# A change to a kernel

A Trainium2 kernel in raw Bass. Each change is traced through the code before it is run; then its result is given, and at the end why.

## The inputs

From the reference program:

~~~python
D_MODEL = 1024
BATCH = 1
SEQ = 1024
DEPTH = 1
DEC_BATCH = 8
DEC_SEQ = 1
PAST_LEN = 8192
PAGE_SIZE = 128
CONV_W = D_MODEL // 2
CONV_K = 3
GLA_HEADS = 4
GLA_V = D_MODEL // 2
GLA_K = GLA_V // 2
GLA_DK = GLA_K // GLA_HEADS
GLA_DV = GLA_V // GLA_HEADS
GLA_RANK = 16
GLA_TAU = 16.0
GLA_CHUNK = 64
MIX_W = CONV_W + GLA_V
IN_COLS = 3 * CONV_W + 2 * GLA_K + 2 * GLA_V + GLA_RANK
IN_SPLITS = (CONV_W, 2 * CONV_W, 3 * CONV_W, 3 * CONV_W + GLA_K, 3 * CONV_W + 2 * GLA_K,
             3 * CONV_W + 2 * GLA_K + GLA_V, 3 * CONV_W + 2 * GLA_K + 2 * GLA_V)
N_MEM = 256
MEM_HEADS = 4
MEM_DH = D_MODEL // MEM_HEADS
N_GROUPS = 4
EXP_PER_GROUP = 4
N_EXPERTS = N_GROUPS * EXP_PER_GROUP
TOP_K_INNER = 2
EXPERT_FF = 256
EPS = 1e-6
kernel_name = "hymba_conv_gla_hiermoe_step"
~~~

The reference program's inputs, by name, type and shape:

~~~text
x_prompt: float32 [1, 1024, 1024]
x_sample: float32 [8, 1, 1024]
state_conv: float32 [1, 8, 2, 512]
state_gla: float32 [1, 8, 4, 64, 128]
cache_mem_k: float32 [1, 8, 256, 4, 256]
cache_mem_v: float32 [1, 8, 256, 4, 256]
mem_prompt: float32 [1, 256, 1024]
norm_mix: float32 [1, 1024]
w_in: float32 [1, 1024, 3088]
conv_w: float32 [1, 3, 512]
gla_gate_up: float32 [1, 16, 256]
gla_gate_b: float32 [1, 256]
gla_out_norm: float32 [1, 512]
w_out: float32 [1, 1024, 1024]
norm_mem: float32 [1, 1024]
w_q: float32 [1, 1024, 1024]
w_k: float32 [1, 1024, 1024]
w_v: float32 [1, 1024, 1024]
w_o: float32 [1, 1024, 1024]
norm_ffn: float32 [1, 1024]
router_group: float32 [1, 1024, 4]
router_group_b: float32 [1, 4]
router_expert: float32 [1, 4, 1024, 4]
router_expert_b: float32 [1, 4, 4]
w_gate: float32 [1, 16, 1024, 256]
w_up: float32 [1, 16, 1024, 256]
w_down: float32 [1, 16, 256, 1024]
norm_final: float32 [1024]
~~~

## The kernel

This version passes the check below. Parts that the changes do not touch are left out, as marked.

~~~python
from contextlib import ExitStack
import concourse.bass as bass
from concourse import mybir
F32 = mybir.dt.float32
F32R = mybir.dt.float32r
BF16 = mybir.dt.bfloat16
I32 = mybir.dt.int32
U32 = mybir.dt.uint32
ALU = mybir.AluOpType
ACT = mybir.ActivationFunctionType
AX = mybir.AxisListType
P = 128
def build(nc, x_prompt, x_sample, state_conv, state_gla, cache_mem_k, cache_mem_v, mem_prompt,
# ... lines 14 to 17 left out
    D = x_prompt.shape[2]
    KB = D // P
    SEQ = x_prompt.shape[1]
    DB = x_sample.shape[0]
    NT = SEQ // P
    TILES = NT + 1
    COLS = SEQ + DB
# ... lines 25 to 29 left out
    QB = HEADS * DK // P
# ... lines 31 to 33 left out
    MEM = mem_prompt.shape[1]
    MB = MEM // P
    MH, DH = 4, D // 4
    NG, EG = 4, 4
    NE = NG * EG
    FF = w_gate.shape[3]
    EPS = 1e-6
    STEPS = 2 * COLS // P + NE
    NSLOT = STEPS * P
    LEAST = COLS // P
    PAD = 1 << 14
    WR = 3
    rows = [P] * NT + [DB]
# ... lines 47 to 51 left out
    def add(kind, i, w, c0, n=P):
# ... lines 53 to 140 left out
    with ctx:
        def sb(name, shape, dt=F32):
            return ctx.enter_context(nc.sbuf_tensor(name, shape, dt))
# ... lines 144 to 147 left out
        def dram(name, shape, dt=F32):
            return nc.dram_tensor(name, shape, dt, kind="Internal").ap()
        d_mkT = dram("d_mkT", [P, KB * MEM])
        d_x1 = dram("d_x1", [COLS, D])
# ... lines 152 to 158 stand in the diff
        w_lo = sb("w_lo", [P, 2, KB, P], F32R)
        RAW = 3
        sizes = dict(feat=KB * COLS, vtm=TILES * VB * P, qk=2 * QB * COLS, zb=QB * COLS, tmp=4 * (COLS + 2),
                     qe=QB * SEQ, raw=RAW * KB * P, S=4 * QB * DV)
        base, tot = {}, 0
# ... lines 164 to 166 left out
        arena = sb("arena", [P, tot])
        def region(k, off=0, n=None, parts=P):
            n = sizes[k] - off if n is None else n
            assert off + n <= sizes[k], (k, off, n)
            return arena[0:parts, base[k] + off:base[k] + off + n]
        ident = sb("ident", [P, P])
        ones = sb("ones", [P, P])
# ... lines 174 to 182 left out
        stT = sb("stT", [P, CB, 2 * DB])
        epsb = sb("epsb", [P, 1])
# ... lines 185 to 191 stand in the diff
        adec = sb("adec", [P, QB, DB])
        L = sb("L", [P, TILES, 20])
        raw = region("raw").rearrange("p (s k n) -> p s k n", s=RAW, k=KB)
        feat = region("feat").rearrange("p (k n) -> p k n", k=KB)
        vtm = region("vtm").rearrange("p (t n) -> p t n", t=TILES)
# ... lines 197 to 200 left out
        S = region("S").rearrange("p (s k v) -> p s k v", s=4, k=QB)
        gain = region("qe", 0, D)
        TW = COLS + 2
        tmp = [region("tmp", i * TW, TW) for i in range(4)]
        xb = [region("tmp", i * TW, D) for i in range(2)]
        hb = [region("tmp", (2 + i) * TW, D) for i in range(2)]
        lrT = region("qk", 3 * COLS, COLS, 16)
        TW = COLS + 2
# ... lines 209 to 211 left out
        sel_a = region("qe", D, DB * P, DB).rearrange("q (b p) -> q b p", b=DB)
        qs = region("S", 0, D, DB)
        cache = [region("tmp", i * MB * D, MB * D).rearrange("p (m d) -> p m d", m=MB) for i in range(2)]
# ... lines 215 to 220 stand in the diff
        grt = region("tmp", 3 * TW + HEADS * P, HEADS * P)
        kdt = [region("tmp", i * QB * P, QB * P) for i in range(2)]
        pT = region("qk", 0, MH * MB * HT).rearrange("p (e n) -> p e n", e=MH * MB)
        pr = [region("zb", i * MH * MEM, MH * MEM).rearrange("p (h m) -> p h m", h=MH) for i in range(2)]
        h3T = [region("zb", i * D, D).rearrange("p (k n) -> p k n", k=KB) for i in range(2)]
        G = [pb("G0", [P, 3, 512]), pb("G1", [P, 3, 512])]
        T = pb("T", [P, 2, 512])
# ... lines 228 to 245 stand in the diff
        x_in = [s["x_in0"], s["x_in1"]]
        N_CONST = 0
        x_out = [s["x_out0"], s["x_out1"]]
        h_out = [s["h_out0"], s["h_out1"]]
        def wait_x_out(eng, j):
            eng.wait_ge(x_out[j % 2], 16 * len([i for i in range(TILES, j + 1) if i % 2 == j % 2]))
        def wait_h_out(eng, j):
            eng.wait_ge(h_out[j % 2], 16 * len([i for i in range(2 * TILES, j + 1) if i % 2 == j % 2]))
# ... lines 254 to 262 left out
            def link(ins):
                count[0] += 1
                ins.then_inc(sm, 1)
                eng.wait_ge(sm, count[0])
# ... lines 267 to 272 left out
        yrows = [y_prompt[0, t * P:(t + 1) * P, :] for t in range(NT)] + [y_sample[:, 0, :]]
        def drows(d, t):
            return d[t * P:t * P + rows[t], :]
# ... lines 276 to 296 left out
        def take(n):
            nonlocal_o[0] += n
            return arena[:, nonlocal_o[0] - n:nonlocal_o[0]]
# ... lines 300 to 318 left out
        ohg, oh1, oh2 = (t3(take(TILES * NG), TILES) for _ in range(3))
        esel, e2, ww, ee = (t3(take(TILES * EG), TILES) for _ in range(4))
        cj = take(NG)
# ... lines 322 to 329 stand in the diff
        tci = sb("tci", [P, NE], I32)
        tab_off = sb("tab_off", [P, STEPS], I32)
        tab_need = sb("tab_need", [P, STEPS], I32)
# ... lines 333 to 339 stand in the diff
        cst = sb("cst", [P, TILES, 4])
        GU = [G[0][:, 0, :], G[1][:, 0, :]]
# ... lines 342 to 351 stand in the diff
        def sp_moe(sp):
            def load_expert(e):
                wv = arena[:, (e % WR) * WSZ:(e % WR + 1) * WSZ]
                gu = wv[:, 0:KB * 2 * FF].rearrange("p (k a f) -> p k a f", k=KB, a=2)
                sp.dma_start(gu[:, :, 0, :], w_gate[0, e].rearrange("(k p) f -> p k f", p=P)).then_inc(wt_in[e % WR], 16)
                sp.dma_start(gu[:, :, 1, :], w_up[0, e].rearrange("(k p) f -> p k f", p=P)).then_inc(wt_in[e % WR], 16)
                sp.dma_start(wv[:, KB * 2 * FF:].rearrange("p (k d) -> p k d", k=FF // P),
                             w_down[0, e].rearrange("(k p) d -> p k d", p=P)).then_inc(wt_in[e % WR], 16)
# ... lines 360 to 373 stand in the diff
                if e + 1 < NE:
                    arrived(e + 1)
                if e + WR < NE:
# ... lines 377 to 380 left out
            rows_out = sp.value_load(tab_last[0:1, 1:2], min_val=16 * LEAST, max_val=8 * STEPS)
            sp.wait_ge(s["moe_done"], steps_done)
            sp.wait_ge(s["y_out0"], rows_out)
# ... lines 384 to 414 stand in the diff
            pool.wait_ge(s["xg_z"], 1)
            def gather(t):
                if t >= 2:
                    pool.wait_ge(s["tx_done"], t - 1)
                pool.indirect_dma_start(out=xg[t % 2], out_offset=None, in_=d_h3,
                                        in_offset=bass.IndirectOffsetOnAxis(ap=tidx[:, t:t + 1].bitcast(U32), axis=0),
                                        bounds_check=COLS - 1, oob_is_err=False).then_inc(s[f"xg_in{t % 2}"], 16)
            def scatter(t):
                pool.wait_ge(s["y_rdy"], t + 1)
                pool.indirect_dma_start(out=d_y, out_offset=bass.IndirectOffsetOnAxis(ap=ridx[:, t:t + 1].bitcast(U32), axis=0),
                                        in_=yb[t % 2], in_offset=None, bounds_check=2 * COLS - 1,
                                        oob_is_err=False).then_inc(s[f"y_out{t % 2}"], 16)
# ... lines 427 to 442 left out
        def pe_moe(pe):
# ... lines 444 to 451 stand in the diff
                pe.wait_ge(s[f"xg_in{b}"], n_in)
# ... lines 453 to 507 left out
        def act_moe(act):
# ... lines 509 to 512 left out
            def rows_in(b, n):
                act.wait_ge(s["tx_done"], n)
                act.copy(hT[b], XT[:, :, :].rearrange("p a (k n) -> p (a k) n", n=P)).then_inc(s["hT_rdy"], 1)
            def gate(b, n):
                act.wait_ge(s["gu_done"], n)
                act.activation(sg[b], GU[b][:, 0:FF], ACT.Silu).then_inc(s["sg_done"], 1)
            def hidden(b, n):
                act.wait_ge(s["ht_done"], n)
                act.copy(hidT[b], HTp).then_inc(s["hidT_rdy"], 1)
            rows_in(0, 1)
            act.wait_ge(s["r_tab"], 1)
# ... lines 524 to 535 left out
            gate(1, last)
            hidden(1, last)
# ... lines 538 to 546 stand in the diff
            link = links["dve"]
            v = nc.vector
# ... lines 549 to 555 stand in the diff
            link(v.memset(valid, 1.0))
            link(v.memset(valid[:, NT:TILES], 0.0))
            link(v.memset(valid[0:DB, NT:TILES], 1.0))
            link(v.memset(tmask, 1.0))
# ... lines 560 to 565 stand in the diff
            def first_max(vals, mx, oh):
                link(v.reduce_max(mx, vals, AX.X))
                link(v.tensor_tensor(oh, vals, bc(mx.unsqueeze(2), [P, TILES, NG]), ALU.is_equal))
# ... lines 569 to 572 left out
            v.tensor_tensor(ee, gl, bc(gmx.unsqueeze(2), [P, TILES, NG]), ALU.subtract).then_inc(s["r_ge"], 1)
# ... lines 574 to 580 left out
            v.tensor_tensor(dlt, m2, m1, ALU.subtract).then_inc(s["r_d"], 1)
# ... lines 582 to 586 left out
            v.tensor_tensor(M, OH1, OH2, ALU.add).then_inc(s["r_M"], 1)
            dve.wait_ge(s["r_gexp"], 1)
            link(v.reduce_sum(gsm, ee, AX.X))
            dve.wait_ge(s["r_dexp"], 1)
# ... lines 591 to 594 left out
            dve.wait_ge(s["r_rank"], 1)
# ... lines 596 to 605 left out
            link(v.tensor_tensor(slotA, T[:, 0, 0:NTE].rearrange("p (t e) -> p t e", t=TILES),
                                 incE.rearrange("p (e t) -> p t e", t=TILES), ALU.add))
            link(v.tensor_tensor(slotA, slotA, bc(tbase.unsqueeze(1), [P, TILES, NE]), ALU.add))
# ... lines 609 to 618 stand in the diff
            link(v.tensor_scalar(tab_need[:, :], est, 1.0, None, ALU.add))
            link(v.tensor_copy(em3, est))
            for j in range(WR, NE, WR):
# ... lines 622 to 625 left out
            link(v.tensor_single_scalar(tab_pairs[:, :], tab_pairs[:, :], 1, ALU.logical_shift_right))
            link(v.tensor_scalar(tab_last[:, 0:1], tab_pairs[:, :], 2.0, 1.0, ALU.mult, ALU.add))
            link(v.tensor_scalar(tab_last[:, 1:2], tab_pairs[:, :], 16.0, None, ALU.mult))
# ... lines 629 to 638 stand in the diff
            def product(b, n, used):
                dve.wait_ge(s["sg_done"], n)
                if used is not None:
                    dve.wait_ge(s["ht_done"], used)
                v.tensor_tensor(hid[b], GU[b][:, FF:2 * FF], sg[b], ALU.mult).then_inc(s["hid_done"], 1)
# ... lines 644 to 659 left out
                        out_rows(1 - b, t + 1, 16 * it)
            last = 2 * pairs
# ... lines 662 to 680 stand in the diff
            link_raw = [0]
            def load_block(n):
                w, c0, width = blocks[n]
                if n >= RAW:
                    sp.wait_ge(s["split_done"], n - RAW + 1)
# ... lines 686 to 717 left out
            for what, i in order:
# ... lines 719 to 762 left out
                elif what == "sq":
# ... lines 764 to 766 left out
                    sp.dma_start(region("vtm", 0, KB * MEM), d_mkT).then_inc(s["mk_in"], 16)
# ... lines 768 to 773 left out
                    for b in range(DB):
                        if b >= 2:
                            sp.wait_ge(s["q_sc"], 2 * b - 2)
                        sp.dma_start(cache[b % 2], cache_mem_k[0, b].rearrange("(m p) h d -> p m (h d)", p=P)).then_inc(s[f"kc_in{b % 2}"], 16)
                    for b in range(DB):
                        sp.wait_ge(s["q_sc"], 2 * DB - (2 if b == 0 else 0))
                        if b >= 2:
                            sp.wait_ge(s["q_o"], b - 1)
                        sp.dma_start(cache[b % 2], cache_mem_v[0, b].rearrange("(m p) h d -> p m (h d)", p=P)).then_inc(s[f"vc_in{b % 2}"], 16)
                elif what == "pv" and i == 1:
# ... lines 784 to 786 left out
                    sp.dma_start(gain, norm_ffn[0].partition_broadcast(P)).then_inc(s["gain_in"], 16)
                    load_x(norm_seq[2 * TILES])
                    load_x(norm_seq[2 * TILES + 1])
            sp_moe(sp)
# ... lines 791 to 798 stand in the diff
        @block.gpsimd
        def _(pool):
            link = chain(pool, s["g_ch"])
# ... lines 802 to 808 stand in the diff
                                    pattern=[[1, P]], channel_multiplier=-1))
            link(pool.affine_select(out=cmask[:, :], in_=cmask[:, :], compare_op=ALU.is_ge, fill=0.0, base=0,
                                    pattern=[[1, P]], channel_multiplier=-1))
# ... lines 812 to 814 left out
            pool.memset(L[:, :, :], 0.0).then_inc(s["masks_rdy"], 1)
            pool_moe(pool)
        @block.tensor
        def _(pe):
# ... lines 819 to 822 left out
            def stream(n, part=(0, KB)):
                kind, b = kinds[n]
                u, slot, width = use(n), n % 2, blocks[n][2]
                if part[0] == 0:
                    pe.wait_ge(s["split_done"], n + 1)
# ... lines 828 to 864 left out
            for what, i in order:
# ... lines 866 to 924 left out
                elif what == "gate":
                    wait_read(pe, at[("lr", 0)])
                    pe.wait_ge(s["const_in"], N_CONST)
                    for b in range(QB):
# ... lines 929 to 933 left out
                        ins.then_inc(s["big_done"], 1)
# ... lines 935 to 949 left out
                elif what == "ga":
                    t = i
# ... lines 952 to 958 stand in the diff
                    for q in range(2):
                        for k in range(QB):
                            ins = pe.matmul(T[:, q, k * P:(k + 1) * P], kT[q * DK:(q + 1) * DK, k, c0:c0 + P],
# ... lines 962 to 1010 left out
                elif what == "gso":
# ... lines 1012 to 1017 left out
                    ins.then_inc(s["gs_o"], 1)
                elif what == "gsm":
                    pe.wait_ge(s["gs_sq"], 1)
                    pe.wait_ge(s["a_rt"], NT)
                    pe.matmul(X[:, 0, 0:HEADS * DB], ones[:, :], gsq[:, 0:HEADS * DB], start=True,
                              stop=True).then_inc(s["gs_ms"], 1)
# ... lines 1024 to 1029 left out
                elif what == "smax":
                    pe.wait_ge(s["q_sc"], 2 * DB)
                    pe.wait_ge(s["s_e"], NT // 2)
# ... lines 1033 to 1035 left out
                elif what == "sprob":
                    pe.wait_ge(s["q_pn"], 1)
                    for m in range(MB):
                        ins = pe.transpose(back[:, 1, m * DB * MH:(m + 1) * DB * MH], sps[:, m * P:(m + 1) * P],
                                           ident[0:DB * MH, 0:DB * MH])
# ... lines 1041 to 1047 stand in the diff
                            if b >= 1:
                                pe.wait_ge(s["q_sc"], 2 * b - 1 + c)
                            pe.matmul(G[c][:, 0, :], sel_a[:, b, :], qs[:, c * 512:(c + 1) * 512], start=True,
                                      stop=True).then_inc(s["q_bc"], 1)
                    def values(b):
# ... lines 1053 to 1063 stand in the diff
                    def scores(t):
                        if t == 0:
                            pe.wait_ge(s["mk_in"], 16)
                        if t >= 2:
                            pe.wait_ge(s["s_e"], t - 1)
# ... lines 1069 to 1105 left out
        def _(act):
# ... lines 1107 to 1163 left out
            def square(i):
# ... lines 1165 to 1176 left out
                act.activation(hb[j % 2][0:r, :], xb[j % 2][0:r, :], ACT.Square,
                               accum_out=ssum[0:r, j, 0:1]).then_inc(s["sq_done"], 1)
# ... lines 1179 to 1206 left out
            for what, i in order:
# ... lines 1208 to 1242 left out
                elif what == "prep":
# ... lines 1244 to 1259 left out
                    act.activation(tmp[1][:, 0:SEQ], tmp[1][:, 0:SEQ], ACT.Exp, scale=-inv).then_inc(s["p_e"], 1)
                elif what == "vT":
                    act.wait_ge(s["v_tr"], i + 1)
                    act.copy(vtm[:, 0:NT, i * P:(i + 1) * P], T[:, :, :].rearrange("p a (t n) -> p (a t) n", n=P)).then_inc(s["vt_ev"], 1)
                    if i == VB - 1:
                        act.wait_ge(s["v_tr"], VB + 1)
                        act.copy(vtm[0:DB, NT, :], T[0:DB, 0, :]).then_inc(s["vt_ev"], 1)
                elif what == "gk":
# ... lines 1268 to 1270 left out
                    act.copy(kdt[i % 2][:, :], X[:, 0, 0:QB * P]).then_inc(s["a_kdt"], 1)
                elif what == "go":
# ... lines 1273 to 1275 left out
                    act.activation(gsq.rearrange("p (q n) -> p q n", q=2), T[:, :, 0:QB * P], ACT.Square).then_inc(s["a_sq"], 1)
# ... lines 1277 to 1280 left out
                    act.activation(grt, X[:, 0, :], ACT.Sqrt, scale=1.0 / DV, bias=epsb[:, 0:1]).then_inc(s["a_rt"], 1)
                elif what == "gso":
# ... lines 1283 to 1289 stand in the diff
                    act.wait_ge(s["gs_ms"], 1)
                    act.wait_ge(s["a_norm"], NT)
                    act.activation(grt[:, 0:n], X[:, 0, 0:n], ACT.Sqrt, scale=1.0 / DV, bias=epsb[:, 0:1]).then_inc(s["gs_rt"], 1)
                elif what == "ysplit":
                    act.wait_ge(s["big_done"], use(at[("g", VB - 1)]) + 1)
                    wait_read(act, at[("cb", CB - 1)])
                    for k in range(KB):
                        if k == CB:
                            act.wait_ge(s["g_used"], VB)
                            act.wait_ge(s["yg_done"], 1)
                        act.copy(act_hi[:, k, :], feat[:, (k + CB) % KB, :]).then_inc(s["ys_hi"], 1)
                elif what == "sq":
                    act.wait_ge(s["q_tr"], 1)
                    act.wait_ge(s["gs_out"], 16 * 2 * QB)
                    act.copy(qs.rearrange("p (a n) -> p a n", a=2), back[0:DB]).then_inc(s["q_ev"], 1)
                elif what == "smax":
                    act.wait_ge(s["q_mx"], 1)
                    act.activation(sps[:, :], back[0:DB * MH, 0, 0:MEM], ACT.Exp, scale=DH ** -0.5, bias=sst[:, 1:2],
# ... lines 1308 to 1317 stand in the diff
                        if t >= 2:
                            act.wait_ge(s["s_tr"], t - 1)
                        pair = (T[:, :, :], back)[t % 2]
                        for h in range(MH):
                            ins = act.activation(pr[t % 2][:, h, :], pair[:, h // 2, (h % 2) * MEM:(h % 2 + 1) * MEM], ACT.Exp,
                                                 scale=DH ** -0.5, bias=smx[:, t % 2, 1, h:h + 1],
                                                 accum_out=smx[:, t % 2, 2, h:h + 1])
                        ins.then_inc(s["s_e"], 1)
# ... lines 1326 to 1333 left out
                    act.copy(pT[:, :, c0:c0 + P], G[0][:, 1:3, :].rearrange("p a (e n) -> p (a e) n", n=P)).then_inc(s["s_pT"], 1)
                elif what == "pv":
                    for k in range(KB):
                        act.wait_ge(s["s_pv"], i * KB + k + 1)
                        act.copy(act_hi[:, k, i * HT:(i + 1) * HT], G[k % 2][:, 0, :]).then_inc(s["s_pvhi"], 1)
            act_moe(act)
        @block.vector
        def _(dve):
# ... lines 1342 to 1348 left out
            def read_out(n):
# ... lines 1350 to 1372 left out
                elif kind == "cb":
                    y = chunks(feat[:, VB + b, :])
                    dve.wait_ge(s["big_done"], u + 1)
                    dve.wait_ge(s["u_used"], b + 1)
                    v.tensor_tensor(y, G[grp[u]][:, :, 0:CH], y, ALU.mult).then_inc(free[grp[u]], 1)
                elif kind == "g":
                    wait_read(dve, n)
                    if b == 0:
                        dve.wait_ge(s["a_norm"], NT)
# ... lines 1382 to 1384 left out
            def evac_lo(f, col0, r):
                dve.wait_ge(s["nhi_done"], f + 1)
                v.tensor_tensor(act_lo[:, :, col0:col0 + r], fwd[f % 2].rearrange("p a (k n) -> p (a k) n", n=P)[:, :, 0:r],
                                act_hi[:, :, col0:col0 + r], ALU.subtract).then_inc(s["nlo_done"], 1)
# ... lines 1389 to 1392 left out
            def residual(i):
# ... lines 1394 to 1396 left out
                r = rows[t]
# ... lines 1398 to 1404 stand in the diff
                same = [x for x in norm_seq if x // TILES == stage]
                p = same.index(i)
                def mean_square(x):
                    jx, rx = nseq[x], rows[x % TILES]
                    dve.wait_ge(s["sq_done"], jx + 1)
                    v.tensor_scalar(ssum[0:rx, jx, 1:2], ssum[0:rx, jx, 0:1], 1.0 / D, EPS, ALU.mult, ALU.add).then_inc(s["ms_done"], 1)
# ... lines 1411 to 1429 left out
            for what, i in order:
# ... lines 1431 to 1505 left out
                elif what == "us":
                    dve.wait_ge(s["a_ds"], NT)
                    v.tensor_copy(sel_g, bcast(ident[0:DB, 0:DB].unsqueeze(2), [DB, DB, P])).then_inc(s["gs_a"], 1)
                elif what == "gsb":
                    for b in (i, i + 1):
                        dve.wait_ge(s["gs_bc"], b + 1)
# ... lines 1512 to 1518 left out
                        ins.then_inc(s["gs_kv"], 1)
                    if i == DB - 2:
                        dve.wait_ge(s["gs_kv"], DB)
                        dve.wait_ge(s["gs_in"], 16 * QB)
# ... lines 1523 to 1528 left out
                        ins.then_inc(s["gs_sn"], 1)
                elif what == "gsm":
                    dve.wait_ge(s["gs_rt"], 1)
# ... lines 1532 to 1538 stand in the diff
                    for h in range(VB):
                        ins = v.scalar_tensor_tensor(feat[:, h, SEQ:COLS], feat[:, h, SEQ:COLS], glag[:, h:h + 1], gsil[:, h, :],
# ... lines 1541 to 1543 left out
                    ins.then_inc(s["yg_done"], 1)
                    for k in range(KB):
                        dve.wait_ge(s["ys_hi"], k + 1)
                        v.tensor_tensor(act_lo[:, k, :], feat[:, (k + CB) % KB, :], act_hi[:, k, :], ALU.subtract).then_inc(s["ys_lo"], 1)
# ... lines 1548 to 1553 stand in the diff
                    dve.wait_ge(s["q_ex"], 1)
                    link(v.reciprocal(sst[:, 3:4], sst[:, 2:3]))
# ... lines 1556 to 1563 stand in the diff
                            dve.wait_ge(s["q_sc"], 2 * b)
                        dve.wait_ge(s[f"kc_in{b % 2}"], 16 * (b // 2 + 1))
                        for c in range(2):
                            dve.wait_ge(s["q_bc"], 2 * b + c + 1)
                            if c == 1:
                                dve.wait_ge(s["q_sc"], 2 * b + 1)
                            for m in range(MB):
                                for j in range(2):
                                    h = 2 * c + j
                                    ins = v.tensor_tensor_reduce(out=kprod, in0=cache[b % 2][:, m, h * DH:(h + 1) * DH],
                                                                 in1=G[c][:, 0, j * DH:(j + 1) * DH], scale=1.0, scalar=0.0,
                                                                 op0=ALU.mult, op1=ALU.add,
                                                                 accum_out=ksc[:, m, b * MH + h:b * MH + h + 1])
                                    if not (m == MB - 1 and j == 1):
                                        link(ins)
                            ins.then_inc(s["q_sc"], 1)
                    def maxima(t):
# ... lines 1581 to 1583 left out
                        v.tensor_scalar(smx[:, t % 2, 1, :], smx[:, t % 2, 0, :], -(DH ** -0.5), None, ALU.mult).then_inc(s["s_mx"], 1)
# ... lines 1585 to 1621 left out
~~~

## The check

Each version is built for the chip and then run in the instruction-level simulator with its race detector on. The run must end, and the outputs must be finite and agree with the reference within bounds. A version can fail by a data race, a semaphore race, a deadlock, NaN or inf, wrong values, a read of memory that it has not written, or a refusal by the build. The simulator fills memory that was never written with NaN and refuses most reads of bytes that still belong to an earlier tile. The race detector takes semaphore waits and drains, with what follows from them, as order. Queue order serves between TensorE's matmuls and transposes, except in the row-tile case below; on another engine it does not order a compute instruction's write after an earlier compute instruction's read, whatever the distance. It also counts as data races, when nothing orders them, two engines on one PSUM bank and 32-partition quadrant, reads included; two matmuls from different row tiles of one tiling mode into one bank and quadrant; and two Pool instructions in which different Q7 cores both read or both write the same 16 partitions, the cores being counted from each operand's start partition. A wait on an engine's compute instruction covers its earlier compute instructions. Most reads of SBUF or PSUM bytes last written under another tensor's name are refused, padding included.

## Change 1, to the kernel above

~~~diff
--- before.py
+++ after.py
@@ -152,7 +152,6 @@
         d_x2 = dram("d_x2", [COLS, D])
         d_h3 = dram("d_h3", [COLS, D])
         d_y = dram("d_y", [2 * COLS, D])
-        d_list = dram("d_list", [NSLOT, 1], I32)
         act_hi = sb("act_hi", [P, KB, COLS], F32R)
         act_lo = sb("act_lo", [P, KB, COLS], F32R)
         w_hi = sb("w_hi", [P, 2, KB, P], F32R)
@@ -185,7 +184,6 @@
         sst = sb("sst", [DB * MH, 4])
         smx = sb("smx", [P, 2, 4, MH])
         ksc = sb("ksc", [P, MB, DB * MH])
-        pTs = sb("pTs", [P, MB, DB * MH])
         sps = sb("sps", [DB * MH, MEM])
         ssum = sb("ssum", [P, 3 * TILES + TILES, 4])
         dec = sb("dec", [P, QB, NCK])
@@ -215,6 +213,8 @@
         mkT = region("vtm", 0, KB * MEM).rearrange("p (k m) -> p k m", k=KB)
         mv_sb = region("vtm", KB * MEM, MB * D).rearrange("p (m d) -> p m d", m=MB)
         kprod = region("vtm", KB * MEM + MB * D, DH)
+        pTz = region("vtm", KB * MEM + MB * D, MB * DB * DB * MH).rearrange("p (m b e) -> p m b e", m=MB, b=DB)
+        so = region("S", 0, D, DB * MH)
         HT = SEQ // 2
         Am = [region("tmp", 2 * TW + i * HEADS * P, HEADS * P).rearrange("p (q k n) -> p q k n", q=2, k=QB) for i in range(2)]
         gsq = region("tmp", 3 * TW, HEADS * P)
@@ -228,18 +228,20 @@
         lower4 = T[:, :, 0:QB * P].rearrange("p q (k n) -> p q k n", k=QB)
         fwd = [T[:, :, :], G[0][:, 1:3, :]]
         back = G[1][:, 1:3, :]
-        names = """const_in ident_rdy ones_rdy masks_rdy raw_in0 raw_in1 raw_in2 hi_done split_done big_done free0 free1
+        def own_head(h):
+            return T[:, 0, 0:KB * DB * MH].rearrange("p (k b e) -> p k b e", k=KB, e=MH)[:, 2 * h:2 * h + 2, :, h]
+        names = """const_in ident_rdy masks_rdy raw_in0 raw_in1 raw_in2 hi_done split_done big_done free0 free1
         x_in0 x_in1 gain_in h_done sq_done ms_done rt_done fwd_done nhi_done nlo_done x_out0 x_out1 h_out0 h_out1 back_done res_done
         mem_in mk_spill mem_tm_tr mem_tm_ev mem_out
         st_in st_tr st_ev u_used g_used us_tr us_ev cs_out z_abs z_ln la_done
         p_d1 p_d2 p_e p_m p_x prep_done v_tr vt_ev
         a_mm a_kd a_cp a_kdt a_ds a_S a_o a_sq a_ms a_rt a_norm
-        gs_in gs_bc gs_kv gs_a gs_sn gs_o gs_oev gs_sq gs_ms gs_rt gs_out yg_done ys_hi ys_lo
+        gs_in gs_bc gs_kv gs_a gs_sn gs_o gs_sq gs_ms gs_rt so_ev so_tr gs_out yg_done ys_hi ys_lo
         mk_in mv_in s_mm s_mx s_e s_p s_tr s_pT s_pv s_pvhi s_pvlo
         kc_in0 kc_in1 vc_in0 vc_in1 q_tr q_ev q_bc q_sc q_t2 q_mx q_ex q_pn q_t3 q_pT q_o q_ohi q_olo
-        r_mm r_L r_ge r_gexp r_d r_dexp r_M r_rank r_slot r_tab iota_rdy l_init l_st l_sc l_in l_f l_tr l_ids
+        r_mm r_L r_ge r_gexp r_d r_dexp r_M r_rank r_slot r_tab iota_rdy l_tr l_ids
         wt_in0 wt_in1 wt_in2 wt_rdy moe_done xg_in0 xg_in1 tx_done hT_rdy gu_done sg_done hid_done ht_done hidT_rdy y_rdy y_out0 y_out1 xg_z
-        c_gain c_in0 c_in1 c_y c_sq c_ms c_rt c_h c_out0 c_out1 a_ch d_ch g_ch""".split()
+        c_gain c_in0 c_in1 c_in2 c_in3 c_y c_sq c_ms c_rt c_h c_out0 c_out1 c_out2 a_ch d_ch g_ch""".split()
         s = {n: sem(n) for n in names}
         raw_in = [s["raw_in0"], s["raw_in1"], s["raw_in2"]]
         free = [s["free0"], s["free1"]]
@@ -322,8 +324,15 @@
         valid, gmx, wmx, gsm, m1, m2, dlt, wt1, wt2, slf = (take(TILES) for _ in range(10))
         tcnt, tend, tbase, one16 = (take(NE) for _ in range(4))
         stepf, est, em3, ec = (take(STEPS) for _ in range(4))
-        lf = take(P)
+        posf = take(P)
+        entry = take(2 * TILES).rearrange("p (c t) -> p c t", c=2)
+        slotpf, slotsf = take(2 * TILES), take(2 * TILES)
         assert nonlocal_o[0] <= tot, (nonlocal_o, tot)
+        n = 2 * TILES
+        at_pos = arena[:, o + 2 * D:o + 2 * D + n * P].rearrange("p (i n) -> p i n", i=n)
+        at_step = arena[:, o + 2 * D + n * P:o + 2 * D + n * (P + STEPS)].rearrange("p (i n) -> p i n", i=n)
+        assert n * (P + STEPS) <= 4 * D + 6 * FF
+        slotp = sb("slotp", [P, 2, TILES], I32)
         slot = sb("slot", [P, 2, TILES], I32)
         rid = sb("rid", [P, TILES, 2], I32)
         stepi = sb("stepi", [P, STEPS], I32)
@@ -333,7 +342,7 @@
         tab_end = sb("tab_end", [P, NE], I32)
         tab_last = sb("tab_last", [P, 2], I32)
         tab_pairs = sb("tab_pairs", [P, 1], I32)
-        lrow = sb("lrow", [STEPS, P], I32)
+        posi = sb("posi", [P, P], I32)
         ridx = sb("ridx", [P, STEPS], I32)
         tidx = sb("tidx", [P, STEPS], I32)
         wcol = sb("wcol", [P, 2, TILES])
@@ -342,10 +351,10 @@
         XT = T
         HTp = G[0][:, 1, 0:FF].rearrange("p (k n) -> p k n", k=FF // P)
         Y = G[1][:, 1:3, :]
-        cy = [arena[:, i * 2 * D:(i + 1) * 2 * D].rearrange("p (r d) -> p r d", r=2) for i in range(2)]
-        cx = [arena[:, (4 + i) * D:(5 + i) * D] for i in range(2)]
-        cg = arena[:, 6 * D:7 * D]
-        co = [arena[:, (7 + i) * D:(8 + i) * D] for i in range(2)]
+        cy = [arena[:, i * 2 * D:(i + 1) * 2 * D].rearrange("p (r d) -> p r d", r=2) for i in range(4)]
+        co = [arena[:, (8 + i) * D:(9 + i) * D] for i in range(3)]
+        cx = [arena[:, (11 + i) * D:(12 + i) * D] for i in range(4)]
+        cg = arena[:, 15 * D:16 * D]
         wt_in = [s["wt_in0"], s["wt_in1"], s["wt_in2"]]
         def step_pairs(eng):
             return eng.value_load(tab_pairs[0:1, 0:1], min_val=0, max_val=STEPS // 2 - LEAST) + LEAST
@@ -360,14 +369,12 @@
             def arrived(e):
                 sp.wait_ge(wt_in[e % WR], 48 * (e // WR + 1))
                 sp.sem_inc(s["wt_rdy"], 1)
-            sp.wait_ge(s["l_st"], 1)
-            sp.dma_start(d_list.rearrange("(a b) o -> a (b o)", a=STEPS), lrow[:, :]).then_inc(s["l_init"], 16)
             sp.wait_ge(s["r_mm"], TILES)
             sp.wait_ge(s["r_L"], TILES)
             for e in range(WR):
+                if e == WR - 1:
+                    sp.wait_ge(s["l_ids"], 1)
                 load_expert(e)
-            sp.wait_ge(s["l_sc"], 16 * 2 * TILES)
-            sp.dma_start(lrow[:, :], d_list.rearrange("(a b) o -> a (b o)", a=STEPS)).then_inc(s["l_in"], 16)
             sp.wait_ge(s["r_tab"], 1)
             arrived(0)
             for e in range(NE):
@@ -384,31 +391,26 @@
             sp.wait_ge(s["y_out1"], rows_out)
             for t in (3 * TILES - 1, 3 * TILES - 2):
                 wait_x_out(sp, t)
-            sp.dma_start(cg, norm_final.partition_broadcast(P)).then_inc(s["c_gain"], 16)
             for t in range(TILES + 2):
+                if t == 1:
+                    sp.dma_start(cg, norm_final.partition_broadcast(P)).then_inc(s["c_gain"], 16)
                 if t < TILES:
                     r = rows[t]
-                    if t >= 2:
-                        sp.wait_ge(s["c_h"], t - 1)
-                    sp.dma_start(cy[t % 2][0:r], d_y[2 * t * P:2 * (t * P + r), :].rearrange("(p r) d -> p r d", r=2)).then_inc(s[f"c_in{t % 2}"], 16)
-                    sp.dma_start(cx[t % 2][0:r, :], drows(d_x2, t)).then_inc(s[f"c_in{t % 2}"], 16)
+                    if t >= 4:
+                        sp.wait_ge(s["c_sq"], t - 3)
+                        sp.wait_ge(s["c_h"], t - 3)
+                    sp.dma_start(cx[t % 4][0:r, :], drows(d_x2, t)).then_inc(s[f"c_in{t % 4}"], 16)
+                    sp.dma_start(cy[t % 4][0:r], d_y[2 * t * P:2 * (t * P + r), :].rearrange("(p r) d -> p r d", r=2)).then_inc(s[f"c_in{t % 4}"], 16)
                 if t >= 2:
-                    sp.wait_ge(s["c_h"], t - 1)
-                    sp.dma_start(yrows[t - 2], co[t % 2][0:rows[t - 2], :]).then_inc(s[f"c_out{t % 2}"], 16)
-            sp.wait_ge(s["c_out0"], 16 * len(range(0, TILES, 2)))
-            sp.wait_ge(s["c_out1"], 16 * len(range(1, TILES, 2)))
+                    u = t - 2
+                    sp.wait_ge(s["c_h"], u + 1)
+                    sp.dma_start(yrows[u], co[u % 3][0:rows[u], :]).then_inc(s[f"c_out{u % 3}"], 16)
+            for i in range(3):
+                sp.wait_ge(s[f"c_out{i}"], 16 * len(range(i, TILES, 3)))
         def pool_moe(pool):
             pool.iota(stepi[:, :], pattern=[[1, STEPS]], base=0, channel_multiplier=0)
+            pool.iota(posi[:, :], pattern=[[1, P]], base=0, channel_multiplier=0)
             pool.iota(rid[:, :, :], pattern=[[2 * P, TILES], [1, 2]], base=0, channel_multiplier=2).then_inc(s["iota_rdy"], 1)
-            pool.wait_ge(s["iota_rdy"], 1)
-            pool.wait_ge(s["l_init"], 16)
-            pool.wait_ge(s["r_slot"], 1)
-            for t in range(TILES):
-                for c in range(2):
-                    r = rows[t]
-                    pool.indirect_dma_start(out=d_list, out_offset=bass.IndirectOffsetOnAxis(ap=slot[0:r, c, t:t + 1].bitcast(U32), axis=0),
-                                            in_=rid[0:r, t, c:c + 1], in_offset=None, bounds_check=NSLOT - 1,
-                                            oob_is_err=False).then_inc(s["l_sc"], 16)
             pool.wait_ge(s["l_ids"], 1)
             wait_h_out(pool, 3 * TILES - 1)
             wait_h_out(pool, 3 * TILES - 2)
@@ -444,8 +446,10 @@
             pe.wait_ge(s["r_M"], 1)
             pe.matmul(T[:, 0, 0:NTE], tri[:, :], M.rearrange("p a b -> p (a b)"), start=True, stop=True)
             pe.matmul(T[:, 1, 0:NTE], ones[:, :], M.rearrange("p a b -> p (a b)"), start=True, stop=True).then_inc(s["r_rank"], 1)
-            pe.wait_ge(s["l_f"], 1)
-            pe.transpose(G[0][:, 2, 0:STEPS], lf[0:STEPS, :], ident[0:STEPS, 0:STEPS]).then_inc(s["l_tr"], 1)
+            pe.wait_ge(s["r_slot"], 1)
+            for i in range(2 * TILES):
+                ins = pe.matmul(G[0][:, 2, 0:STEPS], at_pos[:, i, :], at_step[:, i, :], start=(i == 0), stop=(i == 2 * TILES - 1))
+            ins.then_inc(s["l_tr"], 1)
             pe.wait_ge(s["r_tab"], 1)
             pe.nop().then_inc(s["moe_done"], 1)
             def transpose_rows(b, n_in, hT_used):
@@ -538,9 +542,7 @@
             for t in range(TILES):
                 r = rows[t]
                 act.wait_ge(s["c_y"], t + 1)
-                if t >= 2:
-                    act.wait_ge(s[f"c_out{t % 2}"], 16 * (t // 2))
-                act.activation(co[t % 2][0:r, :], cx[t % 2][0:r, :], ACT.Square, accum_out=cst[0:r, t, 0:1]).then_inc(s["c_sq"], 1)
+                act.activation(cy[t % 4][0:r, 0, :], cx[t % 4][0:r, :], ACT.Square, accum_out=cst[0:r, t, 0:1]).then_inc(s["c_sq"], 1)
                 act.wait_ge(s["c_ms"], t + 1)
                 act.activation(cst[0:r, t, 2:3], cst[0:r, t, 1:2], ACT.Sqrt).then_inc(s["c_rt"], 1)
         def dve_moe(dve):
@@ -549,7 +551,6 @@
             def bc(ap, shape):
                 return ap.to_broadcast(shape)
             dve.wait_ge(s["iota_rdy"], 1)
-            v.memset(lrow[:, :], PAD).then_inc(s["l_st"], 1)
             dve.wait_ge(s["r_L"], TILES)
             for j in range(NG):
                 link(v.memset(cj[:, j:j + 1], float(NG - j)))
@@ -560,6 +561,10 @@
             link(v.memset(t3(tmask, NE)[:, :, 0:1], 0.0))
             link(v.memset(one16, 1.0))
             link(v.tensor_copy(stepf, stepi[:, :]))
+            link(v.tensor_copy(posf, posi[:, :]))
+            link(v.tensor_copy(entry, rid[:, :, :].rearrange("p t c -> p c t")))
+            link(v.tensor_scalar(entry, entry, -float(PAD), None, ALU.add))
+            link(v.tensor_tensor(entry, entry, bc(valid.unsqueeze(1), [P, 2, TILES]), ALU.mult))
             link(v.tensor_tensor(L[:, :, :], L[:, :, :], bc(rb[:, :].unsqueeze(1), [P, TILES, 20]), ALU.add))
             gl = L[:, :, 0:NG]
             el = L[:, :, NG:20].rearrange("p t (g e) -> p t g e", g=NG)
@@ -609,10 +614,17 @@
             for c, OH in enumerate((OH1, OH2)):
                 link(v.tensor_tensor(prod, slotA, OH, ALU.mult))
                 link(v.reduce_sum(slf, prod, AX.X))
-                ins = v.tensor_copy(slot[:, c, :], slf)
-                if c == 0:
-                    link(ins)
-            ins.then_inc(s["r_slot"], 1)
+                link(v.tensor_copy(slot[:, c, :], slf))
+            link(v.tensor_single_scalar(slotp[:, :, :], slot[:, :, :], P - 1, ALU.bitwise_and))
+            link(v.tensor_single_scalar(slot[:, :, :], slot[:, :, :], 7, ALU.logical_shift_right))
+            link(v.tensor_copy(slotpf, slotp[:, :, :].rearrange("p c t -> p (c t)")))
+            link(v.tensor_copy(slotsf, slot[:, :, :].rearrange("p c t -> p (c t)")))
+            n = 2 * TILES
+            wait_h_out(dve, 3 * TILES - 1)
+            wait_h_out(dve, 3 * TILES - 2)
+            link(v.tensor_tensor(at_step, bc(slotsf.unsqueeze(2), [P, n, STEPS]), bc(stepf.unsqueeze(1), [P, n, STEPS]), ALU.is_equal))
+            link(v.tensor_tensor(at_step, at_step, bc(entry.rearrange("p c t -> p (c t)").unsqueeze(2), [P, n, STEPS]), ALU.mult))
+            v.tensor_tensor(at_pos, bc(slotpf.unsqueeze(2), [P, n, P]), bc(posf.unsqueeze(1), [P, n, P]), ALU.is_equal).then_inc(s["r_slot"], 1)
             link(v.tensor_tensor(cmp_, bc(tend.unsqueeze(1), [P, STEPS, NE]), bc(stepf.unsqueeze(2), [P, STEPS, NE]), ALU.is_le))
             link(v.reduce_sum(est, cmp_, AX.X))
             link(v.tensor_scalar(est, est, float(NE - 1), None, ALU.min))
@@ -629,10 +641,8 @@
             link(v.tensor_scalar(tab_pairs[:, :], tab_pairs[:, :], -float(LEAST), None, ALU.add))
             v.tensor_scalar(tab_end[:, :], tend, 1.0, None, ALU.add).then_inc(s["r_tab"], 1)
             dve.wait_ge(s["r_tab"], 1)
-            dve.wait_ge(s["l_in"], 16)
-            v.tensor_copy(lf[0:STEPS, :], lrow[:, :]).then_inc(s["l_f"], 1)
             dve.wait_ge(s["l_tr"], 1)
-            link(v.tensor_copy(ridx[:, :], G[0][:, 2, 0:STEPS]))
+            link(v.tensor_scalar(ridx[:, :], G[0][:, 2, 0:STEPS], float(PAD), None, ALU.add))
             v.tensor_single_scalar(tidx[:, :], ridx[:, :], 1, ALU.logical_shift_right).then_inc(s["l_ids"], 1)
             link(v.memset(xg[0], 0.0))
             v.memset(xg[1], 0.0).then_inc(s["xg_z"], 1)
@@ -662,19 +672,34 @@
             product(1, last, last - 2)
             out_rows(0, last, 16 * (pairs - 1))
             out_rows(1, last + 1, 16 * (pairs - 1))
+            def choice(t, c):
+                r = rows[t]
+                if c == 0:
+                    dve.wait_ge(s[f"c_in{t % 4}"], 32 * (t // 4 + 1))
+                x = cx[t % 4][0:r, :]
+                ins = v.scalar_tensor_tensor(x, cy[t % 4][0:r, c, :], wcol[0:r, c, t:t + 1],
+                                             x, ALU.mult, ALU.add)
+                if c == 0:
+                    link(ins)
+                else:
+                    ins.then_inc(s["c_y"], 1)
+            choice(0, 0)
+            choice(0, 1)
             for t in range(TILES):
                 r = rows[t]
-                dve.wait_ge(s[f"c_in{t % 2}"], 32 * (t // 2 + 1))
-                x = cx[t % 2][0:r, :]
-                link(v.scalar_tensor_tensor(x, cy[t % 2][0:r, 0, :], wcol[0:r, 0, t:t + 1], x, ALU.mult, ALU.add))
-                v.scalar_tensor_tensor(x, cy[t % 2][0:r, 1, :], wcol[0:r, 1, t:t + 1], x, ALU.mult, ALU.add).then_inc(s["c_y"], 1)
+                if t + 1 < TILES:
+                    choice(t + 1, 0)
                 dve.wait_ge(s["c_sq"], t + 1)
                 v.tensor_scalar(cst[0:r, t, 1:2], cst[0:r, t, 0:1], 1.0 / D, EPS, ALU.mult, ALU.add).then_inc(s["c_ms"], 1)
+                if t + 1 < TILES:
+                    choice(t + 1, 1)
                 dve.wait_ge(s["c_rt"], t + 1)
                 link(v.reciprocal(cst[0:r, t, 3:4], cst[0:r, t, 2:3]))
                 if t == 0:
                     dve.wait_ge(s["c_gain"], 16)
-                v.scalar_tensor_tensor(co[t % 2][0:r, :], x, cst[0:r, t, 3:4], cg[0:r, :], ALU.mult, ALU.mult).then_inc(s["c_h"], 1)
+                if t >= 3:
+                    dve.wait_ge(s[f"c_out{t % 3}"], 16 * (t // 3))
+                v.scalar_tensor_tensor(co[t % 3][0:r, :], cx[t % 4][0:r, :], cst[0:r, t, 3:4], cg[0:r, :], ALU.mult, ALU.mult).then_inc(s["c_h"], 1)
         block = ctx.enter_context(nc.Block())
         @block.sync
         def _(sp):
@@ -791,8 +816,8 @@
             sp.wait_ge(s["cs_out"], 16 * 3)
             sp.wait_ge(s["gs_out"], 16 * 2 * QB)
             sp.wait_ge(s["mem_out"], 16 * 2 * MB)
-            wait_x_out(sp, 3 * TILES - 1)
-            wait_x_out(sp, 3 * TILES - 2)
+            wait_x_out(sp, 2 * TILES - 1)
+            wait_x_out(sp, 2 * TILES - 2)
             wait_h_out(sp, 3 * TILES - 1)
             wait_h_out(sp, 3 * TILES - 2)
             sp.wait_ge(s["mk_spill"], 16)
@@ -802,7 +827,7 @@
             link(pool.memset(ident[:, :], 0.0))
             pool.affine_select(out=ident[:, :], in_=ident[:, :], compare_op=ALU.not_equal, fill=1.0, base=0,
                                pattern=[[-1, P]], channel_multiplier=1).then_inc(s["ident_rdy"], 1)
-            pool.memset(ones[:, :], 1.0).then_inc(s["ones_rdy"], 1)
+            link(pool.memset(ones[:, :], 1.0))
             link(pool.memset(tri[:, :], 1.0))
             link(pool.memset(cmask[:, :], 1.0))
             link(pool.affine_select(out=tri[:, :], in_=tri[:, :], compare_op=ALU.is_gt, fill=0.0, base=0,
@@ -952,7 +977,7 @@
                     if t == 0:
                         pe.wait_ge(s["prep_done"], 1)
                         pe.wait_ge(s["vt_ev"], VB + 1)
-                        pe.wait_ge(s["ones_rdy"], 1)
+                        pe.wait_ge(s["masks_rdy"], 1)
                     else:
                         pe.wait_ge(s["a_sq"], t)
                     c0 = t * P
@@ -1041,7 +1066,12 @@
                     ins.then_inc(s["q_t3"], 1)
                     pe.wait_ge(s["q_pT"], 1)
                 elif what == "sout":
-                    pe.wait_ge(s["q_olo"], 1)
+                    pe.wait_ge(s["so_ev"], 1)
+                    pe.wait_ge(s["s_e"], NT)
+                    for k in range(KB):
+                        ins = pe.transpose(T[:, 0, k * DB * MH:(k + 1) * DB * MH], so[:, k * P:(k + 1) * P],
+                                           ident[0:DB * MH, 0:DB * MH])
+                    ins.then_inc(s["so_tr"], 1)
                 elif what == "att":
                     def key_rows(b):
                         for c in range(2):
@@ -1053,11 +1083,10 @@
                         if b == 0:
                             pe.wait_ge(s["s_pvlo"], KB)
                         pe.wait_ge(s[f"vc_in{b % 2}"], 16 * (b // 2 + 1))
-                        for k in range(KB):
+                        for c in range(2):
                             for m in range(MB):
-                                e = b * MH + k * P // DH
-                                ins = pe.matmul(G[0][:, 0, k * DB + b:k * DB + b + 1], cache[b % 2][:, m, k * P:(k + 1) * P],
-                                                pTs[:, m, e:e + 1], start=(m == 0), stop=(m == MB - 1))
+                                ins = pe.matmul(G[c][0:DB * MH, 0, :], pTz[:, m, b, :], cache[b % 2][:, m, c * 512:(c + 1) * 512],
+                                                start=(b == 0 and m == 0), stop=(b == DB - 1 and m == MB - 1))
                         ins.then_inc(s["q_o"], 1)
                     beside = key_rows if i < NT // 2 else values
                     b0 = i % (NT // 2) * PER
@@ -1283,7 +1312,7 @@
                     act.wait_ge(s["gs_o"], 1)
                     n = HEADS * DB
                     act.copy(feat[:, 0:VB, SEQ:COLS].rearrange("p (k q) b -> p q k b", q=2),
-                             T[:, :, 0:QB * DB].rearrange("p q (k b) -> p q k b", k=QB)).then_inc(s["gs_oev"], 1)
+                             T[:, :, 0:QB * DB].rearrange("p q (k b) -> p q k b", k=QB))
                     act.activation(gsq[:, 0:n].rearrange("p (q n) -> p q n", q=2), T[:, :, 0:QB * DB], ACT.Square).then_inc(s["gs_sq"], 1)
                 elif what == "gsm":
                     n = HEADS * DB
@@ -1308,10 +1337,18 @@
                                    accum_out=sst[:, 2:3]).then_inc(s["q_ex"], 1)
                 elif what == "sprob":
                     act.wait_ge(s["q_t3"], 1)
-                    act.copy(pTs[:, :, :], back[:, 1, 0:MB * DB * MH].rearrange("p (m e) -> p m e", m=MB)).then_inc(s["q_pT"], 1)
+                    for b in range(DB):
+                        ins = act.copy(pTz[:, :, b, b * MH:(b + 1) * MH],
+                                       back[:, 1, 0:MB * DB * MH].rearrange("p (m e) -> p m e", m=MB)[:, :, b * MH:(b + 1) * MH])
+                    ins.then_inc(s["q_pT"], 1)
                 elif what == "sout":
                     act.wait_ge(s["q_o"], DB)
-                    act.copy(act_hi[:, :, SEQ:COLS], G[0][:, 0, 0:KB * DB].rearrange("p (k b) -> p k b", k=KB)).then_inc(s["q_ohi"], 1)
+                    act.copy(so[:, 0:512], G[0][0:DB * MH, 0, :])
+                    act.copy(so[:, 512:D], G[1][0:DB * MH, 0, :]).then_inc(s["so_ev"], 1)
+                    act.wait_ge(s["so_tr"], 1)
+                    for h in range(MH):
+                        ins = act.copy(act_hi[:, 2 * h:2 * h + 2, SEQ:COLS], own_head(h))
+                    ins.then_inc(s["q_ohi"], 1)
                 elif what == "att":
                     def probs(t):
                         act.wait_ge(s["s_mx"], t + 1)
@@ -1398,7 +1435,8 @@
                 dve.wait_ge(s["back_done"], (stage - 1) * TILES + t + 1)
                 dve.wait_ge(x_in[j % 2], 16 * (j // 2 + 1))
                 x3 = xb[j % 2][0:r, :].rearrange("p (a n) -> p a n", a=2)
-                v.tensor_tensor(x3, back[0:r], x3, ALU.add).then_inc(s["res_done"], 1)
+                out = xb[j % 2][0:r, :].rearrange("p (a n) -> p a n", a=2)
+                v.tensor_tensor(out, back[0:r], x3, ALU.add).then_inc(s["res_done"], 1)
             def norm_step(i):
                 j, stage, t = nseq[i], i // TILES, i % TILES
                 r = rows[t]
@@ -1532,7 +1570,6 @@
                     n = HEADS * DB
                     link(v.reciprocal(grt[:, 0:n], grt[:, 0:n]))
                     o3 = feat[:, 0:VB, SEQ:COLS].rearrange("p (k q) b -> p q k b", q=2)
-                    dve.wait_ge(s["gs_oev"], 1)
                     link(v.tensor_tensor(o3, o3, grt[:, 0:n].rearrange("p (q k b) -> p q k b", q=2, k=QB), ALU.mult))
                 elif what == "ysplit":
                     dve.wait_ge(s["g_used"], VB)
@@ -1548,6 +1585,8 @@
                 elif what == "sq":
                     v.tensor_copy(sel_a, bcast(ident[0:DB, 0:DB].unsqueeze(2), [DB, DB, P])).then_inc(s["q_ev"], 1)
                 elif what == "smax":
+                    dve.wait_ge(s["q_sc"], 2 * DB)
+                    link(v.memset(pTz, 0.0))
                     dve.wait_ge(s["q_t2"], 1)
                     link(v.reduce_max(sst[:, 0:1], back[0:DB * MH, 0, 0:MEM], AX.X))
                     v.tensor_scalar(sst[:, 1:2], sst[:, 0:1], -(DH ** -0.5), None, ALU.mult).then_inc(s["q_mx"], 1)
@@ -1556,8 +1595,10 @@
                     v.tensor_scalar(sps[:, :], sps[:, :], sst[:, 3:4], None, ALU.mult).then_inc(s["q_pn"], 1)
                 elif what == "sout":
                     dve.wait_ge(s["q_ohi"], 1)
-                    v.tensor_tensor(act_lo[:, :, SEQ:COLS], G[0][:, 0, 0:KB * DB].rearrange("p (k b) -> p k b", k=KB),
-                                    act_hi[:, :, SEQ:COLS], ALU.subtract).then_inc(s["q_olo"], 1)
+                    for h in range(MH):
+                        ins = v.tensor_tensor(act_lo[:, 2 * h:2 * h + 2, SEQ:COLS], own_head(h), act_hi[:, 2 * h:2 * h + 2, SEQ:COLS],
+                                              ALU.subtract)
+                    ins.then_inc(s["q_olo"], 1)
                 elif what == "att":
                     def key_scores(b):
                         if b >= 1:
~~~

### Trace

**Step 1. Hunks in order.**
- `d_list` and `pTs` go. `pTz` (512 floats at the end of `vtm`, over `kprod`) and `so` (`S`, 32 rows, over `qs`) come.
- `own_head(h)` views T bank 0. The semaphore list changes: `ones_rdy`, `gs_oev` and the list-building `l_*` names go; `so_ev`, `so_tr`, `c_in2`, `c_in3`, `c_out2` come.
- `posf`, `entry`, `slotpf`, `slotsf`, `at_pos`, `at_step`, `slotp` and `posi` replace `lf` and `lrow`.
- Final buffers: four `cy`, three `co`, four `cx`, one `cg`.
- SP: list DMAs go, expert 2 waits on `l_ids`, and the final loop is deeper. Pool: scatters go, one iota comes.
- PE: 18 accumulating matmuls replace a transpose. ACT: the final Square writes `cy`. DVE: list arithmetic, and a skewed final loop.
- SP's last `x_out` waits become 2*TILES-1 and 2*TILES-2.
- `ones` is linked, and "ga" waits `masks_rdy`. "sout", `values`, "sprob" and "smax" are reworked. `residual` gains an alias name. `gs_oev` goes.

**Step 2. Does `pTz` fit, and is it filled before it is read?**
`vtm` is 9*4*128 = 4608 floats. The offset is 8*256 + 2*1024 = 4096, plus 2*8*8*4 = 512, ending exactly at 4608. DVE does `dve.wait_ge(s["q_sc"], 2 * DB)` and then a linked memset, so all `kprod` writes are complete. ACT writes after `q_t3`, which PE raises after `q_pn`, a later DVE instruction. PE then waits `q_pT`, raised by the last of eight ACT copies and covering the others. Each copy is [P,2,4] on both sides. The bytes are all written under the name `arena`.

**Step 3. The new value matmuls.**
lhsT is [128,32], rhs [128,512], and the output is 32 partitions of one bank. `start` falls at b=0, m=0 in each of G[0] and G[1], and `stop` at b=7, m=1. Columns other than b*4..b*4+3 are zero, so row b*4+h holds that batch and head.

Could another write clear the banks between batches? Scores use T and `back` (G[1] banks 1,2), and the `pT` evacuation reads G[0] banks 1,2. The first "pv" is finished by `pe.wait_ge(s["s_pvlo"], KB)`. The second must already have followed "sout", because the old result also sat in G[0] bank 0, which "pv" writes. Both banks stay intact.

**Step 4. "sout" itself.**
ACT waits `q_o` 8, copies both banks into `so` and raises `so_ev` on the second copy. `qs` was last read by PE before `q_o`. PE waits `so_ev` and `s_e` NT, so the last probabilities have left T, then transposes [32,128] eight times into T columns 0..255. Column k*32 + b*4 + e matches `own_head`, and k = 2h, 2h+1 are head h's 256 features. DVE reads T after `q_ohi`, so ACT and DVE are not on that bank together.

PE's own `q_olo` wait in "sout" has gone. Who protects T and `act_lo` columns SEQ..COLS? DVE's "sout" precedes its second "pv" subtractions, so a wait on the later `s_pvlo` covers it. PE's waits before the memory output projection are left out. "pv" itself writes G bank 0, already emptied through `so_ev`. No printed PE write to T comes sooner.

Deadlock would need the last `s_e` to be issued after "sout" on ACT. That part of "att" is left out, and nothing printed suggests it.

**Step 5. `gs_oev` and `ones_rdy`.**
DVE "gsm" waits `gs_rt`, which ACT raises after the copy that used to raise `gs_oev`, so it is covered. `masks_rdy` sits on a Pool instruction after the `ones` memset, which now has its own link. PE's later uses of `ones` follow in queue order.

**Step 6. The list arithmetic.**
STEPS = 2064//128 + 16 = 32, n = 18, and n*(128+32) = 2880 against 5632. `entry` is rid - 16384, zeroed on invalid rows. The slot is split by `& 127` and `>> 7`. The matmul contracts tokens into [128 positions, 32 steps], and adding 16384 gives rid where a slot is filled and PAD elsewhere. PAD >> 1 = 8192 is out of bounds and skipped, as before. The integers stay within 2^14, one term each. `entry` is ordered (c t), like both flattened slots. `iota_rdy` is on the last of the three iotas. Every dependent DVE instruction is linked, and `r_slot` on the last one covers `at_step`. `ins` exists and raises `l_tr` after all 18 reads.

**Step 7. Who else owns the `at_pos` bytes?**
With `sizes` laid out in order, `tmp` starts at 19056. `o` is left out; if it is WR*WSZ = 18432, `at_pos` begins at 20480 and `at_step` ends at 23360. That meets the tail of `xb[1]`, both `hb`, and the start of `gain`. The `hb` stores are closed by the two `wait_h_out(dve, ...)` lines, and `gain` readers are earlier DVE work before those stores.

Is the last `x_out` store from `xb[1]` still reading? DVE has no printed `x_out` wait. The DMA page of the Trainium skill says a later completed descriptor on one queue of one engine implies earlier ones have finished reading, but not how the detector treats that. On the same layout the passing `memset(xg[0])` and `memset(xg[1])` also covered `xb` bytes with no printed `x_out` wait. This remains a doubt, not a finding.

Later, `hT`, `sg` and `hid` occupy this range, but only after gathers that follow `l_ids`, itself after `l_tr`.

**Step 8. Expert 2 and `l_ids`.**
SP blocks before expert 2. `l_ids` needs DVE, PE, ACT, Pool's iotas and already issued stores, none of them an expert load, so there is no cycle. Pool's gathers wait on the same semaphore.

**Step 9. The final loop by hand.**
Buffers end at 16*1024 = 16384, inside the three weight slots (18432). `moe_done` and the load waits free them.

t=0: SP loads cx0, cy0. DVE runs choice 0 to `c_y` 1, ACT squares into cy0 after it, and DVE starts choice(1,0), which waits `c_in1` 32. `cg` is issued at t=1 without a blocking wait, before DVE needs it.

t=4: SP waits `c_sq` 1 and `c_h` 1, then reuses slot 0. DVE at t=3 waits `c_in0` 64, and SP reaches that load after `c_h` 2, raised at DVE's t=1. `co[0]` waits `c_out0` 16, the store of tile 0 issued at SP's t=2.

t=8: `c_in0` 96, and `co[2]` waits `c_out2` 32. The last store, u=8, waits `c_h` 9. The final waits are 48 on each of three.

The read of `cx` by the last product follows `c_sq`, which follows `c_y`, so choice 1 has landed. No cycle appears.

**Step 10. SP's reduced `x_out` waits.**
They come after `sp_moe`, which still waits 3*TILES-1 and 3*TILES-2 before reading `d_x2`. The lower counts are already met. The `residual` alias is the same view as before.

**Step 11. Forecast.**
No certain fault was met. The riskiest new access is DVE's write of `at_pos` over former `tmp` bytes, closed for `hb` by `wait_h_out(dve, 3 * TILES - 1)` and its neighbour. The `xb` part rests on unseen layout and order, so a data race is the main alternative. A pass is the likelier result.

Verdict before the run: it passes the check (chance of passing: 70 in 100).

### Result

The version passed the check.

## Why change 1 passed

A near version failed with a data race:

~~~text
RaceCondition: Single-core race (core 0)
WRITE(arena) without proper synchronization with prior op READ(arena) that updates h_out1 to 64, but this WRITE only waited on h_out1 >= 48. The prior op is SDMA packets on HWDGE queue of SP (qSPDynamicHW) engines 0,1,2,3,4,5,6,7,8,9,10,11,12,13,14,15 (#168 on engine 0).
Prior Instruction I-386 :  SP DMACopy wait:S[h_done]>=26 out=[dt.float32@d_h3_set+917504:[[1024, 128], [1, 1024]]] in=[dt.float32@arena_set+22158:[[29336, 128], [1, 1024]]] queue=qSPDynamicHW mode=Copy oob_is_err=True cce_op=AluOpType.bypass single_packet=False ant_dge_precooked=True  update:S[h_out1]+=16
[cut]
~~~

From that version to this one:

~~~diff
--- before.py
+++ after.py
@@ -621,4 +621,6 @@
             link(v.tensor_copy(slotsf, slot[:, :, :].rearrange("p c t -> p (c t)")))
             n = 2 * TILES
+            wait_h_out(dve, 3 * TILES - 1)
+            wait_h_out(dve, 3 * TILES - 2)
             link(v.tensor_tensor(at_step, bc(slotsf.unsqueeze(2), [P, n, STEPS]), bc(stepf.unsqueeze(1), [P, n, STEPS]), ALU.is_equal))
             link(v.tensor_tensor(at_step, at_step, bc(entry.rearrange("p c t -> p (c t)").unsqueeze(2), [P, n, STEPS]), ALU.mult))
~~~

The place most likely to break is the scratch for the new one-hot matrices. `at_pos` and `at_step` start at `o + 2 * D`, inside `tmp`, where `hb[0]` and `hb[1]` may still be read by the stores to `d_h3`. `wait_h_out(dve, 3 * TILES - 1)` and `wait_h_out(dve, 3 * TILES - 2)` stand before the first write.

The near version lacks only those two lines. Its message names the read at arena offset 22158. With `tmp` at 19056 and TW = 1034, that is `hb[1]`, 22158 to 23182. The output offset 917504 is row 896, tile 7, norm 25. For j = 25 the helper counts 19, 21, 23, 25, hence 64 on `h_out1`, the value the message demands; the writer had only 48. If `o` is 18432, as likely, `at_pos` is 20480 to 22784 and `at_step` 22784 to 23360, so the unnamed write is likely the first `at_step` instruction. For j = 26 the other wait gives 80 on `h_out0`, covering `hb[0]`, which `at_pos` overlaps.

The deciding rule is from the message and the check: before an engine overwrites bytes that a DMA reads, a wait or drain, or what follows from one, must order that read before the write; here it is the wait on the store's own semaphore.

On a chip. No chip run of this version is shown, and a pass in the simulator leaves that open.

The trace in hindsight. Step 7 decided it: it placed the new arrays over "both `hb`" and closed that with the `wait_h_out` lines. The message's offset 22158 confirms its `tmp` base of 19056. Step 7 rests on a guessed `o` and on unseen `xg` placement, steps 3 and 4 on an unprinted order of "sout" and "pv". The pass settles its `xb[1]` doubt for the simulator: no race was reported there, although DVE has no printed `x_out` wait. Which ordering covered that store is not shown.

To carry over. When new scratch is laid over a buffer that earlier DMA stores read, compute the overlap and check that a wait or drain, or what follows from one, orders the writer after the last store on each alternating semaphore.
